# A change to a kernel

A Trainium2 kernel in raw Bass. Each change is traced through the code before it is run; then its result is given, and at the end why.

## The inputs

From the reference program:

~~~python
D_MODEL = 1024
BATCH = 1
SEQ = 512
DEPTH = 2
DEC_BATCH = 1
DEC_SEQ = 256
PAST_LEN = 128
HEAD_DIM = 64
N_HEADS_A = 8
N_KV_A = 2
N_HEADS_B = 8
D_A = N_HEADS_A * HEAD_DIM
D_KV_A = N_KV_A * HEAD_DIM
D_B = N_HEADS_B * HEAD_DIM
D_MIX = D_A + D_B
D_IN = D_A + 2 * D_KV_A + 3 * D_B
WINDOW_A = 128
DILATION_PAIRS = ((128, 1), (512, 4), (2048, 16))
MEM_LEN = 256
N_HEADS_X = 4
HEAD_DIM_X = 128
D_X = N_HEADS_X * HEAD_DIM_X
D_FF = 2816
CONV_WIDTH = 3
ROPE_THETA = 10000.0
EPS = 1e-6
NEG = -1e30
kernel_name = 'hybrid_parallel_swa_dilated_encoder'
_drawn_inputs = setup_inputs
def setup_inputs(seed: int = 0) -> dict:
    key = jax.random.key(seed)
    ks = jax.random.split(key, 24)
    def nrm(k, shape, s):
        return jax.random.normal(k, shape, jnp.float32) * s
    def gain(k, shape):
        return 1.0 + 0.05 * jax.random.normal(k, shape, jnp.float32)
    return {
        'x_prompt': nrm(ks[0], (BATCH, SEQ, D_MODEL), 1.0),
        'x_sample': nrm(ks[1], (DEC_BATCH, DEC_SEQ, D_MODEL), 1.0),
        'mem_prompt': nrm(ks[2], (BATCH, MEM_LEN, D_MODEL), 1.0),
        'mem_sample': nrm(ks[3], (DEC_BATCH, MEM_LEN, D_MODEL), 1.0),
        'g_mix': gain(ks[4], (DEPTH, D_MODEL)),
        'w_in': nrm(ks[5], (DEPTH, D_MODEL, D_IN), D_MODEL ** -0.5),
        'sink_a': nrm(ks[6], (DEPTH, N_HEADS_A), 0.5),
        'g_out_a': gain(ks[7], (DEPTH, D_A)),
        'g_out_b': gain(ks[8], (DEPTH, D_B)),
        'w_out': nrm(ks[9], (DEPTH, D_MIX, D_MODEL), (2 * D_MIX) ** -0.5),
        'g_cross': gain(ks[10], (DEPTH, D_MODEL)),
        'g_mem': gain(ks[11], (DEPTH, D_MODEL)),
        'w_cq': nrm(ks[12], (DEPTH, D_MODEL, D_X), D_MODEL ** -0.5),
        'w_ckv': nrm(ks[13], (DEPTH, D_MODEL, 2 * D_X), D_MODEL ** -0.5),
        'w_co': nrm(ks[14], (DEPTH, D_X, D_MODEL), (2 * D_X) ** -0.5),
        'g_ffn': gain(ks[15], (DEPTH, D_MODEL)),
        'w_gu': nrm(ks[16], (DEPTH, D_MODEL, 2 * D_FF), D_MODEL ** -0.5),
        'conv_w': nrm(ks[17], (DEPTH, CONV_WIDTH, D_FF), CONV_WIDTH ** -0.5),
        'conv_b': nrm(ks[18], (DEPTH, D_FF), 0.02),
        'w_down': nrm(ks[19], (DEPTH, D_FF, D_MODEL), (2 * D_FF) ** -0.5),
        'g_final': gain(ks[20], (D_MODEL,)),
    }
def setup_inputs(seed=0):
    import zlib
    import numpy as np
    out = dict(_drawn_inputs(seed))
    spreads = {}
    factors = {'sink_a': 8.0, 'g_cross': 8.0, 'g_mem': 8.0, 'conv_b': 5.924}
    for name, (base, spread) in spreads.items():
        noise = np.random.default_rng([zlib.crc32(name.encode()), seed]).standard_normal(out[name].shape)
        drawn = base * np.exp(spread * noise) if base else spread * noise
        out[name] = __import__('jax').numpy.asarray(drawn.astype(out[name].dtype))
    for name, factor in factors.items():
        out[name] = (out[name] * factor).astype(out[name].dtype)
    return out
~~~

## The kernel

This version passes the check below. Parts that the changes do not touch are left out, as marked.

~~~python
from contextlib import ExitStack
from itertools import product
import numpy as np
import concourse.bass as bass
from concourse import mybir
F32, F32R, I32 = mybir.dt.float32, mybir.dt.float32r, mybir.dt.int32
ALU = mybir.AluOpType
ACT = mybir.ActivationFunctionType
P = 128
DEPTH = 2
D = 1024
KD = D // P
SEQ, DEC_SEQ, MEM = 512, 256, 256
TOK = SEQ + DEC_SEQ
HALF = TOK // 2
NT = TOK // P
MTOK = 2 * MEM
NM = MTOK // P
HD = 64
HA, HB, HX, HDX = 8, 8, 4, 128
DA = HA * HD
FF = 2816
NF = FF // P
GROUPS = [8, 8, 6]
TILE = 1024
EPS = 1e-6
NEG = -1e30
SCALE = HD ** -0.5
SCALE_X = HDX ** -0.5
WINDOW_A = 128
DILATION_PAIRS = ((128, 1), (512, 4), (2048, 16))
REGION = 9216
GROUP = {"A": 4, "B0": 4, "B1": 4, "X": 2}
STAGES = ("A", "B0", "B1", "X")
FIRST = 3
AHEAD = 3
SOONER = 12
PIECE = TILE // 4
OA = 28
EARLY = 15
OVER = 1
WAIT = 3
DOWN0 = 3 * NT
EARLIER = 2
CONV_COLS = 4 * NF
PR_SLOTS = 4
NORMS = ("mix", "cross", "ffn")
COLUMNS = NORMS + ("out",)
PARTS = ((0, 4), (4, 6))
UP_BEGUN = 3
def stream(t):
    return (0, SEQ) if t < SEQ // P else (SEQ, TOK)
def units(stage):
    out = []
    if stage == "X":
        for h0 in (0, 2):
            for t in range(NT):
                m0 = 0 if stream(t)[0] == 0 else MEM
                out += [(t, h0, m0, m0 + MEM), (t, h0 + 1, m0, m0 + MEM)]
        return out
    if stage == "A":
        for t, n in product(range(NT), range(HA)):
            s0, s1 = stream(t)
            out.append((t, n // 2 + (n % 2) * 4, max(s0, (t - 1) * P), min(s1, (t + 2) * P)))
        return out
    for t0, m, j, u in product(range(0, NT, 2), range(2), range(2), range(2)):
        out.append((t0 + j, 2 * m + u) + stream(t0 + j))
    return out
def paired_items(stages):
    pairs = [(stage, i) for stage in stages for i in range(0, len(units(stage)), 2)]
    steps = []
    for n in range(len(pairs) + 2):
        step = []
        two = [(pairs[n][0], pairs[n][1] + j) for j in range(2)] if n < len(pairs) else []
        back = [(pairs[n - 1][0], pairs[n - 1][1] + j) for j in range(2)] if 0 < n <= len(pairs) else []
        step += [("score",) + u for u in two]
        done = pairs[n - 2] if n > 1 else None
        full = None
        if done and (done[1] + 2) % GROUP[done[0]] == 0:
            full = (done[0], done[1] // GROUP[done[0]])
            step.append(("take",) + full)
        step += [("softmax",) + u for u in two]
        step += [("t", "probs") + u for u in back]
        step += [("exp",) + u for u in two]
        if full:
            step += [("t", "heads") + full, ("normalise",) + full]
        if two and two[0][0] == "A" and two[1][1] % GROUP["A"] == GROUP["A"] - 1:
            step.append(("sink", "A", two[1][1] // GROUP["A"]))
        if full and full[0] == "B1" and full[1] % 2:
            step += [("square", "ob1", full[1] - 1), ("square", "ob1", full[1])]
        if back and back[1][1] % GROUP[back[1][0]] == GROUP[back[1][0]] - 1:
            step.append(("values", back[1][0], back[1][1] // GROUP[back[1][0]]))
        steps.append(step)
    return steps
def beside(step, side):
    at = [n for n, it in enumerate(step) if it[:2] == ("t", "heads")] or \
        [n for n, it in enumerate(step) if it[0] in ("value", "values")] or [len(step)]
    first = len(side)
    if at[0] < len(step) and step[at[0]][0] == "t":
        first = 2 if len(side) > 3 else 1
    return step[:at[0]] + flat(side[:first]) + step[at[0]:] + flat(side[first:])
def attention_items(stage, lag_t=2, lag_pv=3):
    us = [(stage, i) for i in range(len(units(stage)))]
    steps = []
    for n in range(len(us) + lag_pv + 1):
        step = []
        if n < len(us):
            step.append(("score",) + us[n])
        i = us[n - lag_pv - 1][1] if n > lag_pv else 0
        full = ("gather", stage, i // GROUP[stage]) if n > lag_pv and (i + 1) % GROUP[stage] == 0 else None
# ... lines 111 to 114 left out
        if full:
            step += [full, ("normalise",) + full[1:]]
        if n < len(us):
            step.append(("exp",) + us[n])
        if 0 <= n - lag_pv < len(us):
            step.append(("value",) + us[n - lag_pv])
        steps.append(step)
    return steps
def probs_slot_before(stage, i):
    us = [(s, j) for s in ("A", "B0", "B1") for j in range(len(units(s)))] if stage != "X" else \
        [(stage, j) for j in range(len(units(stage)))]
    n = us.index((stage, i)) - PR_SLOTS
    return us[n] if n >= 0 else None
def keys_landed(stage, i):
    return (units(stage)[i][3] - 1) // (2 * P)
def qkv_items(stage):
    out = []
    pend = []
    for c in range(3):
        for k in range(KD):
            for p in range(3):
                out.append([("qkv", stage, c, k, p)])
                if k == KD - 1:
                    out[-1].append(("raw", stage, c, p))
            if pend:
                out[-1] += pend.pop(0)
        turned = c < 2 or stage == "A"
        pend = [[("prep", stage, c, 0)], [("prep", stage, c, 1)], [("prep", stage, c, 2)]]
        if turned:
            pend[1].append(("t", "qk", stage, c, 0))
            pend[2].append(("t", "qk", stage, c, 1))
            pend.append([("t", "qk", stage, c, 2)])
    return out + pend
def sums_items(what, c):
    return [("square", what, t, c) for t in range(NT)]
def turn_items(what, k):
    return [("t", what, k, part) for part in range(len(PARTS))]
STATS, TURNED = range(2)
def first_half_out():
    out = []
    for c in (1, 0):
        for r in range(NT // 2):
            out += [[("outa", c, r, k)] for k in range(KD // 2)]
            out[-1] += [("keep", t) if c else ("add", "outa", c, t) for t in (2 * r, 2 * r + 1)]
    return out
def beside_first_dilated(third, oa):
    out = [third[5 * i:5 * i + 5] for i in range(len(third) // 5)]
    for i, item in enumerate(oa):
        out[i].append(item)
    for k, step in zip(range(KD // 2), out[-KD // 2:]):
        for part, item in enumerate(turn_items("out", k)):
            step.insert(3 + 2 * part, [item])
    out[-1] += third[len(third) // 5 * 5:] + [[("unspill", 0)]]
    return out
def beside_second_dilated():
    dense = first_half_out()
    out = [dense[i:i + 2] for i in range(0, len(dense), 2)]
    out[2].insert(0, [("memload", b, TURNED) for b in range(2)])
    turn = turn_items("out", KD // 2) + turn_items("out", KD // 2 + 1)
    for i, item in enumerate(turn):
        out[3 + 2 * i].insert(1, [item])
    for b in range(2):
        out[7 + b].append([("scale", "mem", b)])
    for t in range(NT):
        out[5 + t].append([("square", "ob0", t)])
    return out
def mem_keys():
    out = []
    for h in range(HX):
        for k in range(0, KD, 2):
            out.append([("memk", h, k)])
        out[-1].append(("split", "kx", h))
    return out
def mem_values():
    out = []
    for c in range(2):
        for k in range(KD):
            out.append([("memv", c, k)])
        out[-1] += [("split", "vx", 2 * c), ("split", "vx", 2 * c + 1)]
    return out
def first_heads_out():
    out = []
    for c in range(2):
        for r in range(NT // 2):
            out += [[("coa", c, r, 0)], [("coa", c, r, 1)]]
            out[-1] += [("add", "coa", c, 2 * r), ("add", "coa", c, 2 * r + 1)]
    return out
def weave(main, side):
    out, done = [], 0
    for i, step in enumerate(main):
        want = (i + 1) * len(side) // len(main)
        out += beside(step, side[done:want])
        done = want
    return out
def beside_each(steps, sides):
    out = []
    for i, step in enumerate(steps):
        out += beside(step, sides[i] if i < len(sides) else [])
    return out
def flat(steps):
    return [x for s in steps for x in s]
def spread(late, steps, apart):
    out = []
    for i, step in enumerate(steps):
        if i % apart == 0 and i // apart < len(late):
            out.append(late[i // apart])
        out.append(step)
    return out
def first_block():
    gate, up = ([("gu", u, k) for k in range(KD)] for u in range(2))
    turn = {k: turn_items("ffn", k) for k in range(3, KD)}
    sums = sums_items("ffn", 1)
    out = gate[:1] + turn[3] + gate[1:2] + turn[4] + gate[2:4] + turn[5] + sums[:2]
    out += up[:2] + turn[6] + sums[2:4] + gate[4:5] + up[2:3] + turn[7] + sums[4:] + [("rstd", "ffn")]
    return out + gate[5:] + up[3:] + turn_items("row", 0)
def plan_layer():
# ... lines 231 to 242 left out
    for c in range(2):
        items += flat(first[:3 * KD])
        first = first[3 * KD:]
        items += [("square", "mem", 2 * c), ("square", "mem", 2 * c + 1)]
        if c == 0:
            items += [("memload", 2, STATS), ("memload", 3, STATS)]
    items += flat(first[:-4]) + first[-4]
    items += flat(second[:EARLY])
    items += first[-3][1:]
    side = [second[EARLY], first[-3][:1] + second[EARLY + 1]]
    side += [second[EARLY + 2], first[-2] + second[EARLY + 3], second[EARLY + 4], first[-1] + second[EARLY + 5]]
    side += second[EARLY + 6:]
    for part in range(4):
        side[12 + 3 * part].append(("rstd", "mem", part))
    steps = paired_items(("A", "B0", "B1"))
    a, b = len(units("A")) // 2 + OVER, (len(units("A")) + len(units("B0"))) // 2 + OVER
    items += weave(steps[:a], side[:-3] + spread(side[-3:], third[:SOONER], 3))
    oa = [[("square", "oa", t)] for t in range(NT)] + [[("rstd", "oa", part)] for part in range(4)]
    items += beside_each(steps[a:b], beside_first_dilated(third[SOONER:], oa))
    items += beside_each(steps[b:-1], beside_second_dilated())
    last = steps[-1]
    turn = [("t", "mem", b, half) for b in range(NM) for half in range(2)]
    side = [last[1:] + [("memload", 2, TURNED)], turn[2:3], turn_items("out", 6)]
    side += [turn_items("out", 7) + [("rstd", "ob"), ("unspill", 1), ("memload", 3, TURNED)]]
    side += [turn[3:4] + [("scale", "mem", 2)], turn[4:5], [turn[5], ("scale", "mem", 3), turn[6]], turn[7:]]
    items += last[:1] + turn[:2]
    for step, (k, half) in zip(side, product(range(KD // 2, KD), range(2))):
        items += [("out", 0, k, half)]
        if k == KD - 1:
            items += [("add", "out", 0, t) for t in range(3 * half, 3 * half + 3)]
        items += step
    turn = [[]] + [turn_items("cross", k) for k in range(4)] + [[("part", t) for t in range(NT)]]
    for step, (k, half) in zip(turn + [[]] * 2, product(range(KD // 2, KD), range(2))):
        items += [("out", 1, k, half)]
        if k == KD - 1:
            items += [("add", "out", 1, t) for t in range(3 * half, 3 * half + 3)]
        items += step
    side = mem_values()
    items += flat(side[:FIRST])
    items += weave([turn_items("cross", k) for k in range(4, KD)], side[FIRST:])
    items += sums_items("cross", 0) + sums_items("cross", 1) + [("rstd", "cross")]
    items += flat(mem_keys())
    q = [[("crossq", h, k)] for h in range(HX) for k in range(KD)]
    for h in range(HX):
        q[h * KD + KD - 1].append(("split", "qx", h))
    steps = attention_items("X")
    items += flat(q[:2 * KD + AHEAD])
# ... lines 290 to 293 left out
        for i, (k, half) in enumerate(product(range(HX // 2, HX), range(2))):
# ... lines 295 to 303 left out
S_BANK, O_BANK, T_BANK = 3, 5, 6
KEY_BANKS = (4, 5, 2, 3)
def out_bank(stage, g):
    return 2 if stage == "X" and g % 2 == 1 else O_BANK
def q_banks(h):
    return (2, S_BANK) if h == 1 else (0, 1)
# ... lines 310 to 340 left out
        self.number, self.total, self.before, self.acc = {}, {}, {}, {}
# ... lines 342 to 354 left out
    def upto(self, kind, item):
        i = self.items.index(item)
        return sum(x[0] == kind for x in self.items[:i])
def trunk_kernel(nc, x_in, mem_in, weights, gains, gain_cols, sinks, conv, tables, masks, eye, x_hbm, out, totals):
    plan = Plan()
    number, total = plan.number, plan.total
    TPL = weights.shape[0] // DEPTH
    PRE = TPL - 2 * NF - NF
    with ExitStack() as ctx:
        def sb(name, shape, dt=F32):
            return ctx.enter_context(nc.sbuf_tensor(name, shape, dt))
        def sem(name):
            return ctx.enter_context(nc.semaphore(name))
        X = sb("x_residual", [P, NT, D])
        XT = sb("x_turned", [P, 2, KD * TOK], F32R)
        W_IN = sb("w_landed_tile", [P, 2, TILE])
        W_HI = sb("w_hi", [P, 2, TILE], F32R)
        W_LO = sb("w_lo", [P, 2, TILE], F32R)
        R = sb("regions", [P, 2, REGION], F32R)
        SCR = sb("scratch", [P, 3 * TILE])
        G = sb("gain", [P, D])
        GC = sb("gain_columns", [P, (DEPTH + 1) * len(COLUMNS) * KD])
        GL = sb("gain_columns_of_layer", [P, len(COLUMNS) * KD])
        with nc.sbuf_tensor("rows", [P, NT * 512], F32) as FROWS:
            pass
        PL = sb("probs_turned_low", [P, NT * 512], F32R)
        NRS = sb("minus_scaled_rstd", [P, NT])
        PR = sb("probs", [P, PR_SLOTS, 512])
        PT = sb("probs_turned", [P, 4 * 512], F32R)
        ROT = sb("rope_tables", [P, 2, SEQ // P, HD])
        MASK_A = sb("mask_a", [P, 3 * P])
        MASK_B = sb("mask_b", [P, 2 * SEQ - P])
        EYE = sb("eye", [P, P])
        CONV = sb("conv", [P, CONV_COLS])
        SINKS = sb("sinks", [P, DEPTH * HA])
        SINK = sb("sink", [P, HA])
        ST = sb("sums", [P, 34])
        JUNK = sb("squares_unused", [P, 256])
        SV = sb("mean_squares", [P, 34])
        SI = sb("halved_bits", [P, 34], I32)
        RS = sb("rstd", [P, 34])
        SN = sb("newton", [P, 34])
        NB = sb("minus_maxima", [P, 16])
        ZERO = sb("zero", [P, 1])
        FIRSTS = sb("table_of_layer", [P, 1])
        DEN = sb("denominators", [P, 16])
        SD = sb("max_minus_sink", [P, 4])
        SE = sb("sink_exp", [P, 4])
        RD = sb("reciprocals", [P, 16])
        PS = ctx.enter_context(nc.psum_tensor("ps", [P, 8, 512], F32))
# ... lines 405 to 430 left out
        exp_done = sem("exp_done")
# ... lines 432 to 437 left out
        maxed = sem("maxed")
# ... lines 439 to 447 left out
        dve_step = sem("dve_step")
# ... lines 449 to 457 left out
        HIT, LOT = 0, 1
# ... lines 459 to 478 left out
        ROWS = FROWS[:, 0:2 * TOK].rearrange("p (b n) -> p b n", b=2)
        RSROW = FROWS[:, 2 * TOK:3 * TOK]
        part = FROWS[:, :].rearrange("p (t n) -> p t n", t=NT)
        def pt(stage, s):
            low = R[:, 1, 0:2048] if stage == "B1" else PL[:, 0:2048]
            return (low if s else PT[:, :]).rearrange("p (v b n) -> p v b n", v=2, b=4)
        pt_x = PT[:, :].rearrange("p (i s n) -> p i s n", i=2, s=2)
        def heads(stage):
            return SCR[:, 2048:2560] if stage == "B1" else FROWS[:, 2048:2560]
        oa_squares = FROWS[:, 2560:3072]
        stat = [FROWS[:, i * D:(i + 1) * D] for i in range(2)]
        def scr(n):
            return SCR[:, n * TILE:(n + 1) * TILE]
# ... lines 492 to 497 left out
        def sum_column(it):
            what, t = it[1:3]
            first = {"mem": 2 * NT, "ob0": NT, "ob1": 16 + NT, "oa": OA}.get(what, 0)
            return first + t + (16 if it[3:] == (1,) else 0)
        def mem_slot(l, b, use):
            slot = b % 2 if use == STATS else b % 3
            if slot == 0:
                return 0, 16 * (4 * l + (2 if use == TURNED else 0) + (b > 0) + 1)
            if slot == 1:
                return 1, 16 * (3 * l + (b // 2 + 1 if use == STATS else 3))
            return 2, 16 * (l + 1)
        def prep_index(it):
            return it[2] * 3 + it[3]
        def t_bank(it):
            return T_BANK + (number[it]) % 2
# ... lines 513 to 564 left out
        def gain_column(it):
            col = COLUMNS.index(it[1]) * KD + it[2]
            return GL[:, col:col + 1]
        def added_before(l, c, t):
            return DOWN0 + (6 * l - 2 + c) * NT + t + 1
        def attn_bank(stage, g):
            if stage == "X":
                bank = PS[:, out_bank(stage, g), :].rearrange("p (u s c) -> p u s c", u=GROUP[stage], s=2)
                return [bank[:, :, s] for s in range(2)]
            bank = PS[:, t_bank(("t", "heads", stage, g)), :].rearrange("p (n v s c) -> p n v s c", n=2, v=2, s=2)
            return [bank[:, :, :, s] for s in range(2)]
        def attn_out(stage, g):
            t = units(stage)[g * GROUP[stage]][0]
            if stage == "A":
                heads = X[:, t, 0:512].rearrange("p (v h c) -> p h v c", v=2, h=4)
                return heads[:, 2 * (g % 2):2 * (g % 2) + 2]
            if stage == "X":
                return ox[:, t, (g // NT) * 256:(g // NT) * 256 + 256].rearrange("p (u c) -> p u c", u=GROUP[stage])
            at = (512 if stage == "B0" else 768) + g % 2 * 128
            return X[:, t:t + 2, at:at + 128].rearrange("p t (u c) -> p t u c", u=2)
        def halves(row):
            return row.rearrange("p (a n) -> p a n", a=2)
        def split_views(what, n):
            if what == "kx":
                return [region("X", "k")[s][:, n, :] for s in range(2)], PS[:, KEY_BANKS[n], :]
            if what == "qx":
                first = q_banks(n)[0]
                return ([halves(region("X", "q")[s][:, n, :]) for s in range(2)], PS[:, first:first + 2, 0:HALF])
            c, i = n // 2, n % 2
            v = region("X", "v")[:, 2 * i:2 * i + 2, 2 * c:2 * c + 2]
            return ([v[:, :, :, s, :] for s in range(2)],
                    PS[:, n, :].rearrange("p (j h n) -> p j h n", j=2, h=2))
        def wait_apart(eng, *waits):
            waits = [(semaphore, value if isinstance(value, int) else eng.to_reg(value)) for semaphore, value in waits]
            eng.wait_ge(const_landed, 16 * 2)
            for semaphore, value in waits:
                eng.wait_ge(semaphore, value)
        def rows_of(t):
            return out[t * P:(t + 2) * P, :].rearrange("(a p) n -> p a n", a=2)
        block = ctx.enter_context(nc.Block())
        @block.sync
        def _(sp):
# ... lines 607 to 621 left out
            for t in range(0, NT, 2):
                sp.wait_ge(scaled, DEPTH * total["scale"] + t + 2)
                sp.dma_start(rows_of(t)[:, :, 512:D], X[:, t:t + 2, 512:D]).then_inc(out_landed[0], 16)
            sp.wait_ge(out_landed[0], 16 * NT // 2)
        @block.gpsimd
        def _(pool):
# ... lines 628 to 638 left out
            for t in range(NT):
                pool.wait_ge(act_step, DEPTH * total["square"] + t + 1)
                nc.gpsimd.tensor_tensor(X[:, t, 0:512], X[:, t, 0:512], G[:, 0:512],
                                        ALU.mult).then_inc(halves_made, 1)
        @block.tensor
        def _(pe):
            tile_at = [0]
            state = {}
            def at(l, it):
                return l * total[it[0]] + number[it]
# ... lines 649 to 669 left out
            def begin_tile(index):
                pe.wait_ge(w_split, index + 1)
                state["begin"] = True
            def mm(dst, lhsT, rhs, start, stop):
                ins = pe.matmul(dst, lhsT, rhs, start=start, stop=stop, skip_group_check=True)
                if state.pop("begin", False):
                    ins.then_inc(w_begun, 1)
                return ins
            def acts_first(dst, act, w_slot, w_cols, start, stop):
                mm(dst, act[0], W_HI[:, w_slot, w_cols], start, False)
                mm(dst, act[0], W_LO[:, w_slot, w_cols], False, False)
                return mm(dst, act[1], W_HI[:, w_slot, w_cols], False, stop)
            def weights_first(dst, act, w_slot, w_cols, start, stop):
                for d, a in zip(dst, act):
                    mm(d, W_HI[:, w_slot, w_cols], a[0], start, False)
                    mm(d, W_HI[:, w_slot, w_cols], a[1], False, False)
                for d, a in zip(dst, act):
                    ins = mm(d, W_LO[:, w_slot, w_cols], a[0], False, stop)
                return ins
            def do(l, it):
                kind = it[0]
                if kind == "t":
                    free(l, it, t_bank(it))
                    what = it[1]
                    if what == "out":
                        k, last = it[2], PARTS[it[3]][1] - 1
                        group = ("A", 2 * last + 1) if k < 4 else (("B0", "B1")[k // 2 - 2], last // 2 * 2 + k % 2)
                        pe.wait_ge(normalised, at(l, ("normalise",) + group))
                    elif what == "mem":
                        pe.wait_ge(scaled, at(l, ("scale", what, it[2])))
                    elif what == "mix":
                        t0, t1 = PARTS[it[3]]
# ... lines 702 to 712 left out
                    elif what == "ox":
                        pe.wait_ge(normalised, at(l, ("normalise", "X", it[3] * NT + it[2])))
                    elif what == "heads":
                        pe.wait_ge(taken, at(l, ("take",) + it[2:]))
# ... lines 717 to 753 left out
                elif kind == "memv":
# ... lines 755 to 759 left out
                    if c == 0 and k == 0:
                        pe.wait_ge(lo_done, at(l, ("t", "mem", NM - 1, 1)))
                    for b in range(NM):
                        bank = 2 * c + b // 2
# ... lines 764 to 771 left out
                elif kind == "crossq":
# ... lines 773 to 784 left out
                    if h == 0:
                        pe.wait_ge(lo_done, at(l, ("t", "cross", k, 1)))
                    ins = weights_first([PS[:, b, 0:HALF] for b in (first, second)],
                                        [[xt[s][:, k, h0:h0 + HALF] for s in range(2)] for h0 in (0, HALF)],
# ... lines 789 to 909 left out
                elif kind == "value":
# ... lines 911 to 928 left out
                    if i % group == group - 1:
                        ins.then_inc(valued, 1)
            def hidden_block(l, g_first, j, b, last_turned=None):
                n = l * NF + g_first + j
                for u in range(2):
# ... lines 934 to 962 left out
            def last_down_chunk(l, chunk, first_tile, g_first):
                def part(j, t):
                    for k in (2 * j, 2 * j + 1):
                        ins = acts_first(PS[:, t, :], [hid[s][:, k * TOK + t * P:k * TOK + (t + 1) * P]
                                                       for s in range(2)],
                                         (j + 1) % 2, slice((k % 2) * 512, (k % 2) * 512 + 512), k == 0, k == 5)
                    return ins
# ... lines 970 to 977 left out
                for t in range(NT):
                    part(2, t).then_inc(down_ready, 1)
                    if t + NT // 2 < NT:
                        part(1, t + NT // 2)
# ... lines 982 to 1009 left out
        def _(act):
            total_steps = total["square"]
            steps = [0]
            def at(l, it):
                return l * total[it[0]] + number[it]
            def own(l, ins):
                ins.then_inc(act_step, 1)
                steps[0] += 1
                act.wait_ge(act_step, l * total_steps + steps[0])
# ... lines 1019 to 1022 left out
            def residual_square(t, c):
                half = slice(512 * c, 512 * c + 512)
                return nc.scalar.activation(scr(2)[:, half], X[:, t, half], ACT.Square,
                                            accum_out=ST[:, 16 * c + t:16 * c + t + 1])
            def load_gain(l):
                act.wait_ge(scaled, l * total["scale"])
                act.dma_start(G[:, :], gains[bass.ds(l, 1), :].broadcast_to([P, D])) \
                    .then_inc(gain_landed, 16)
            def do(l, it):
# ... lines 1032 to 1037 left out
                elif kind == "square":
# ... lines 1039 to 1044 left out
                    else:
                        if what == "oa":
                            c = slice(0, 512)
                            junk = oa_squares
                            act.wait_ge(normalised, at(l, ("normalise", "A", 2 * t + 1)))
                        elif what in ("ob0", "ob1"):
                            stage = "B" + what[2]
                            c = slice(512, 768) if what == "ob0" else slice(768, D)
                            act.wait_ge(normalised, at(l, ("normalise", stage, t // 2 * 2 + 1)))
                        else:
                            c = slice(512 * it[3], 512 * it[3] + 512)
                            act.wait_ge(added, at(l, ("add", "out" if what == "cross" else "co", it[3], t)))
                        src = X[:, t, c]
                        if what == "ffn":
# ... lines 1059 to 1067 left out
                elif kind == "t" and it[1] in COLUMNS:
# ... lines 1069 to 1072 left out
                    (hi, _), src = t_dst(it)
                    nc.scalar.activation(hi, src, ACT.Copy, scale=gain_column(it)).then_inc(hi_done, 1)
                elif kind == "take":
                    act.wait_ge(heads_out, at(l, it))
                    nc.scalar.copy(heads(it[1]), PS[:, O_BANK, :]).then_inc(taken, 1)
                elif kind == "t" and it[1] == "heads":
                    _, _, stage, g = it
# ... lines 1080 to 1090 left out
                elif kind == "unspill":
                    half = it[1]
                    c = slice(512 * half, 512 * half + 512)
                    act.wait_ge(turned, at(l, ("t", "out", 4 * half + 3, 1)))
                    act.dma_start(X[:, :, c], x_hbm[:, :, c]).then_inc(x_back[half], 16)
                elif kind == "gain":
                    load_gain(l)
                elif kind == "memload":
# ... lines 1099 to 1101 left out
                    elif use == TURNED and b == 0:
                        act.wait_ge(prepped, l * total["prep"] + total["prep"])
                        act.wait_ge(lo_done, at(l, ("t", "qk", "B1", 1, 2)))
                    elif use == TURNED and b == 2:
                        act.wait_ge(turned, at(l, ("t", "heads", "B1", len(units("B1")) // GROUP["B1"] - 1)))
                    elif use == TURNED and b == 3:
                        act.wait_ge(turned, at(l, ("t", "mem", 0, 1)))
                    slot, count = mem_slot(l, b, use)
                    act.dma_start(stat[slot] if use == STATS else scr(slot), mem_in[b * P:(b + 1) * P, :]).then_inc(mem_landed[slot], 16)
                elif kind == "raw":
# ... lines 1112 to 1117 left out
                    for j in range(2):
                        half = slice(256 * j, 256 * j + 256)
                        ins = nc.scalar.activation(raw[p][:, half], PS[:, p, half], ACT.Copy,
                                                   scale=RS[:, 2 * p + j:2 * p + j + 1])
                    ins.then_inc(raw_done, 1)
                elif kind == "prep":
                    _, stage, c, p = it
                    if c == 2:
                        act.wait_ge(raw_done, at(l, ("raw", stage, c, p)))
                        first = P if stage == "A" else 0
                        src = raw[p].rearrange("p (j n) -> p j n", j=2)[:, :, first:256]
                        nc.scalar.copy(region(stage, "v")[:, 2 * p:2 * p + 2, :, HIT],
                                       src.rearrange("p j (h c) -> p j h c", c=HD)).then_inc(v_hi, 1)
                elif kind == "exp":
                    _, stage, i = it
                    t, h, k0, k1 = units(stage)[i]
                    col = i % 16
                    act.wait_ge(maxed, at(l, it))
                    p = PR[:, i % PR_SLOTS, 0:k1 - k0]
                    nc.scalar.activation(p, p, ACT.Exp, bias=NB[:, col:col + 1], scale=-1.0,
                                         accum_out=DEN[:, col:col + 1]).then_inc(exp_done, 1)
                elif kind == "sink":
                    act.wait_ge(sink_diff, at(l, it))
                    nc.scalar.activation(SE[:, :], SD[:, :], ACT.Exp, scale=-1.0).then_inc(sink_done, 1)
                elif kind == "gather":
                    _, stage, g = it
                    act.wait_ge(valued, at(l, it))
                    nc.scalar.copy(attn_out(stage, g), attn_bank(stage, g)[0]).then_inc(half_out, 1)
                elif kind == "keep":
# ... lines 1147 to 1150 left out
                    nc.scalar.activation(part[:, t, :], PS[:, 1 + t % 2, :], ACT.Copy,
                                         scale=RS[:, OA + t:OA + t + 1]).then_inc(kept, 1)
                elif kind == "split":
                    _, what, n = it
# ... lines 1155 to 1161 left out
                def hidden(n, j, b):
                    act.wait_ge(conv_done, 2 * n + 2)
                    nc.scalar.activation(gelu[b], gate[b], ACT.Gelu).then_inc(gelu_done, 1)
                    act.wait_ge(hid_made, n + 3)
                    nc.scalar.copy(hid[HIT][:, bass.ds(j * TOK, TOK)], gelu[b]).then_inc(hid_hi, 1)
# ... lines 1167 to 1182 left out
            for t in range(NT):
                act.wait_ge(rs_ready, 2 * DEPTH + (1 if t < EARLIER else 2))
                nc.scalar.activation(X[:, t, 0:512], X[:, t, 0:512], ACT.Copy,
                                     scale=RS[:, t:t + 1]).then_inc(halves_scaled, 1)
                if t % 2:
                    act.wait_ge(halves_scaled, t + 1)
# ... lines 1189 to 1191 left out
        def _(dve):
            total_steps = totals.get("dve", 1)
            steps = [0]
            def at(l, it):
                return l * total[it[0]] + number[it]
            def own(l, ins):
                ins.then_inc(dve_step, 1)
                steps[0] += 1
                dve.wait_ge(dve_step, l * total_steps + steps[0])
            def rstd(l, first, n, width, parts=range(4)):
                c = slice(first, first + n)
                v, y, z, h = SV[:, c], RS[:, c], SN[:, c], SI[:, c]
                for part in parts:
                    if part == 0:
                        own(l, nc.vector.tensor_scalar(v, ST[:, c], 1.0 / width, EPS, ALU.mult, ALU.add))
                        own(l, nc.vector.tensor_scalar(h, v.bitcast(I32), 1, None, ALU.logical_shift_right))
                        own(l, nc.vector.tensor_scalar(y.bitcast(I32), h, -1, 0x5F3759DF, ALU.mult, ALU.add))
                    else:
                        own(l, nc.vector.scalar_tensor_tensor(z, y, -0.5, v, ALU.mult, ALU.mult))
                        own(l, nc.vector.tensor_tensor(z, z, y, ALU.mult))
                        own(l, nc.vector.scalar_tensor_tensor(y, z, 1.5, y, ALU.add, ALU.mult))
            def do(l, it):
                kind = it[0]
                if kind == "rstd":
                    what = it[1]
                    dve.wait_ge(act_step, l * total["square"] + squares(it))
                    if what in ("mix", "cross", "ffn", "ob"):
                        first = NT if what == "ob" else 0
# ... lines 1220 to 1278 left out
                        def table(a, d0, d1):
                            return a[:, t4:t4 + 2, d0:d1].unsqueeze(2).broadcast_to([P, 2, heads, d1 - d0])
# ... lines 1281 to 1290 left out
                    if c == 2:
                        dve.wait_ge(v_hi, l * 9 + 3 * STAGES.index(stage) + p + 1)
                        hi, lo = [region(stage, "v")[:, 2 * p:2 * p + 2, :, s] for s in range(2)]
                        ins = nc.vector.tensor_tensor(lo, src[:, :, first:256].rearrange("p j (h c) -> p j h c", c=HD),
                                                      hi.bitcast(F32), ALU.subtract)
                    ins.then_inc(prepped, 1)
                elif kind == "softmax":
                    _, stage, i = it
                    t, h, k0, k1 = units(stage)[i]
                    col = i % 16
                    waits = [(scored, at(l, ("score", stage, i)))]
                    if probs_slot_before(stage, i):
                        waits.append((turned, at(l, ("t", "probs") + probs_slot_before(stage, i))))
                    wait_apart(dve, *waits)
                    scale, least = -SCALE, -3.0 * NEG
                    if stage == "A":
                        mask = MASK_A[:, k0 - (t - 1) * P:k1 - (t - 1) * P]
                        least = SINK[:, i % HA:i % HA + 1]
                    elif stage == "X":
                        mask, scale = ZERO[:, 0:1].broadcast_to([P, k1 - k0]), NRS[:, t:t + 1]
                    else:
                        mask = MASK_B[:, k0 - t * P + SEQ - P:k1 - t * P + SEQ - P]
                    nc.vector.tensor_tensor_reduce(PR[:, i % PR_SLOTS, 0:k1 - k0], PS[:, S_BANK + i % 2, 0:k1 - k0],
                                                   mask, scale, least, ALU.add, ALU.min,
                                                   NB[:, col:col + 1]).then_inc(maxed, 1)
                elif kind == "sink":
                    g = it[2]
# ... lines 1318 to 1320 left out
                                            ALU.subtract).then_inc(sink_diff, 1)
                elif kind == "gather":
                    _, stage, g = it
                    dve.wait_ge(half_out, at(l, it))
                    dst = attn_out(stage, g)
                    nc.vector.tensor_tensor(dst, attn_bank(stage, g)[1], dst, ALU.add).then_inc(out_read, 1)
                elif kind == "normalise":
                    _, stage, g = it
                    group = GROUP[stage]
                    c = (g * group) % 16
                    dve.wait_ge(exp_done, at(l, ("softmax", stage, (g + 1) * group - 1)))
                    if stage == "A":
                        dve.wait_ge(sink_done, at(l, ("sink", stage, g)))
                        own(l, nc.vector.tensor_tensor(DEN[:, c:c + 4], DEN[:, c:c + 4], SE[:, :], ALU.add))
                    own(l, nc.vector.reciprocal(RD[:, c:c + group], DEN[:, c:c + group]))
                    dst = attn_out(stage, g)
                    per = RD[:, c:c + group]
                    if stage == "X":
                        dve.wait_ge(out_read, at(l, ("gather", stage, g)))
                    else:
                        dve.wait_ge(lo_done, at(l, ("t", "heads", stage, g)))
                        per = per.rearrange("p (n v) -> p n v", v=2)
                    nc.vector.tensor_tensor(dst, dst, per.unsqueeze(len(dst.shape) - 1).broadcast_to(list(dst.shape)),
# ... lines 1344 to 1349 left out
                elif kind == "add":
# ... lines 1351 to 1356 left out
                    elif which == "out":
                        dve.wait_ge(parted, at(l, ("part", t)))
                    dve.wait_ge(acc_ready, l * total["acc"] + plan.acc[it])
                    if which in ("outa", "out"):
# ... lines 1361 to 1366 left out
                elif kind == "part":
# ... lines 1368 to 1371 left out
                    dve.wait_ge(kept, at(l, ("keep", t)))
                    nc.vector.tensor_tensor(x, x, part[:, t, :], ALU.add).then_inc(parted, 1)
            def squares(it):
                i = plan.items.index(it)
                return sum(x[0] == "square" for x in plan.items[:i])
# ... lines 1377 to 1379 left out
            def columns(l):
                nc.vector.tensor_copy(GL[:, :], GC[:, bass.ds(l * len(COLUMNS) * KD, len(COLUMNS) * KD)]) \
                    .then_inc(cols_ready, 1)
                dve.wait_ge(cols_ready, l + 1)
# ... lines 1384 to 1393 left out
                    def w(i):
                        return CONV[:, bass.ds(jj * 4 + i, 1)]
# ... lines 1396 to 1420 left out
                def down(chunk, c, tiles=range(NT)):
                    for t in tiles:
                        dve.wait_ge(down_ready, chunk * NT + t + 1)
                        x = X[:, t, bass.ds(c * 512, 512)]
                        nc.vector.tensor_tensor(x, PS[:, t, :], x, ALU.add).then_inc(down_added, 1)
# ... lines 1426 to 1440 left out
            def last_rstd(t0, t1):
                dve.wait_ge(act_step, DEPTH * total["square"] + NT + t1)
                own(DEPTH, nc.vector.tensor_tensor(ST[:, t0:t1], ST[:, t0:t1], ST[:, 16 + t0:16 + t1], ALU.add))
                rstd(DEPTH, t0, t1 - t0, D)
                dve.sem_inc(rs_ready, 1)
            def last_scale(t0, t1):
                for t in range(t0, t1):
                    nc.vector.scalar_tensor_tensor(X[:, t, 512:D], X[:, t, 512:D], RS[:, t:t + 1], G[:, 512:D],
                                                   ALU.mult, ALU.mult).then_inc(scaled, 1)
# ... lines 1450 to 1461 left out
    def put(w, k0, nk, cols):
        block = w[k0 * P:(k0 + nk) * P][:, cols]
        tiles.append(block.reshape(nk, P, -1).transpose(1, 0, 2).reshape(P, TILE))
# ... lines 1465 to 1496 left out
def rope_tables():
    inv = 1.0 / (np.float32(10000.0) ** (np.arange(0, HD, 2, dtype=np.float32) / np.float32(HD)))
    ang = np.arange(SEQ, dtype=np.float32)[:, None] * inv[None, :].astype(np.float32)
    c, s = np.cos(ang), np.sin(ang)
    both = np.stack([np.concatenate([c, c], 1), np.concatenate([-s, s], 1)]).astype(np.float32)
    return np.ascontiguousarray(both.reshape(2, SEQ // P, P, HD).transpose(2, 0, 1, 3))
def mask_strips():
    p = np.arange(P)[:, None]
    ja = np.arange(3 * P)[None, :] - P
    a = np.where(np.abs(ja - p) <= WINDOW_A, 0.0, NEG)
    jb = np.arange(2 * SEQ - P)[None, :] - (SEQ - P)
    d = np.abs(jb - p)
    count = sum(((d % r == 0) & (d <= w // 2)).astype(np.float64) for w, r in DILATION_PAIRS)
    b = np.where(count > 0, np.log(np.maximum(count, 1)) / SCALE, NEG)
    return np.concatenate([a, b], 1).astype(np.float32)
def build(make, arrays):
    totals = {}
    for _ in range(2):
        nc = make()
        args = {n: nc.dram_tensor(n + "_dram", a.shape, F32, kind="ExternalInput").ap() for n, a in arrays.items()}
        x_hbm = nc.dram_tensor("x_hbm", (P, NT, D), F32, kind="Internal").ap()
        out = nc.dram_tensor("out", (TOK, D), F32, kind="ExternalOutput").ap()
        trunk_kernel(nc, args["x_in"], args["mem_in"], args["weights"], args["gains"], args["gain_cols"], args["sinks"],
                     args["conv"], args["tables"], args["masks"], args["eye"], x_hbm, out, totals)
    return nc
# ... lines 1522 to 1541 left out
def kernel(**inputs):
    from concourse import bacc
    from concourse.bass_utils import run_bass_kernel_spmd
    arrays = {n: np.ascontiguousarray(a) for n, a in lay_out({n: np.asarray(a) for n, a in inputs.items()}).items()}
    nc = build(lambda: bacc.Bacc("TRN2", target_bir_lowering=False, num_devices=1, dynamic_dma_scratch_size=1024), arrays)
    r = run_bass_kernel_spmd(nc, [{n + "_dram": a for n, a in arrays.items()}], core_ids=[0])
    y = r.results[0]["out"]
    return y[None, 0:SEQ], y[None, SEQ:TOK]
~~~

## The check

Each version is built for the chip and then run in the instruction-level simulator with its race detector on. The run must end, and the outputs must be finite and agree with the reference within bounds. A version can fail by a data race, a semaphore race, a deadlock, NaN or inf, wrong values, a read of memory that it has not written, or a refusal by the build. The simulator fills memory that was never written with NaN and refuses most reads of bytes that still belong to an earlier tile.

## Change 1, to the kernel above

~~~diff
--- before.py
+++ after.py
@@ -69,6 +69,7 @@
 def paired_items(stages):
     pairs = [(stage, i) for stage in stages for i in range(0, len(units(stage)), 2)]
     steps = []
+    last = None
     for n in range(len(pairs) + 2):
         step = []
         two = [(pairs[n][0], pairs[n][1] + j) for j in range(2)] if n < len(pairs) else []
@@ -81,17 +82,26 @@
             step.append(("take",) + full)
         step += [("softmax",) + u for u in two]
         step += [("t", "probs") + u for u in back]
-        step += [("exp",) + u for u in two]
-        if full:
-            step += [("t", "heads") + full, ("normalise",) + full]
-        if two and two[0][0] == "A" and two[1][1] % GROUP["A"] == GROUP["A"] - 1:
-            step.append(("sink", "A", two[1][1] // GROUP["A"]))
-        if full and full[0] == "B1" and full[1] % 2:
-            step += [("square", "ob1", full[1] - 1), ("square", "ob1", full[1])]
+        exps = [("exp",) + u for u in two]
+        step += (exps[:1] + [("t", "heads") + full] + exps[1:]) if full else exps
+        if two == [("A", 2), ("A", 3)]:
+            step.append(("sink", "A", 0))
+        if last:
+            step += normalised_items(last)
+        last = full
         if back and back[1][1] % GROUP[back[1][0]] == GROUP[back[1][0]] - 1:
             step.append(("values", back[1][0], back[1][1] // GROUP[back[1][0]]))
         steps.append(step)
+    steps[-1] += normalised_items(last)
     return steps
+def normalised_items(group):
+    stage, g = group
+    out = [("normalise", stage, g)]
+    if stage == "A" and g + 1 < len(units("A")) // GROUP["A"]:
+        out.append(("sink", "A", g + 1))
+    if stage == "B1" and g % 2:
+        out += [("square", "ob1", g - 1), ("square", "ob1", g)]
+    return out
 def beside(step, side):
     at = [n for n, it in enumerate(step) if it[:2] == ("t", "heads")] or \
         [n for n, it in enumerate(step) if it[0] in ("value", "values")] or [len(step)]
@@ -128,6 +138,7 @@
 def keys_landed(stage, i):
     return (units(stage)[i][3] - 1) // (2 * P)
 def qkv_items(stage):
+    apart = {"A": 1, "B0": 3, "B1": 4}[stage]
     out = []
     pend = []
     for c in range(3):
@@ -136,8 +147,8 @@
                 out.append([("qkv", stage, c, k, p)])
                 if k == KD - 1:
                     out[-1].append(("raw", stage, c, p))
-            if pend:
-                out[-1] += pend.pop(0)
+                if pend and (3 * k + p) % apart == 0:
+                    out[-1] += pend.pop(0)
         turned = c < 2 or stage == "A"
         pend = [[("prep", stage, c, 0)], [("prep", stage, c, 1)], [("prep", stage, c, 2)]]
         if turned:
@@ -173,6 +184,8 @@
     turn = turn_items("out", KD // 2) + turn_items("out", KD // 2 + 1)
     for i, item in enumerate(turn):
         out[3 + 2 * i].insert(1, [item])
+    for part in range(4):
+        out[part].append([("rstd", "mem", part)])
     for b in range(2):
         out[7 + b].append([("scale", "mem", b)])
     for t in range(NT):
@@ -252,8 +265,6 @@
     side = [second[EARLY], first[-3][:1] + second[EARLY + 1]]
     side += [second[EARLY + 2], first[-2] + second[EARLY + 3], second[EARLY + 4], first[-1] + second[EARLY + 5]]
     side += second[EARLY + 6:]
-    for part in range(4):
-        side[12 + 3 * part].append(("rstd", "mem", part))
     steps = paired_items(("A", "B0", "B1"))
     a, b = len(units("A")) // 2 + OVER, (len(units("A")) + len(units("B0"))) // 2 + OVER
     items += weave(steps[:a], side[:-3] + spread(side[-3:], third[:SOONER], 3))
@@ -262,17 +273,18 @@
     items += beside_each(steps[b:-1], beside_second_dilated())
     last = steps[-1]
     turn = [("t", "mem", b, half) for b in range(NM) for half in range(2)]
-    side = [last[1:] + [("memload", 2, TURNED)], turn[2:3], turn_items("out", 6)]
-    side += [turn_items("out", 7) + [("rstd", "ob"), ("unspill", 1), ("memload", 3, TURNED)]]
-    side += [turn[3:4] + [("scale", "mem", 2)], turn[4:5], [turn[5], ("scale", "mem", 3), turn[6]], turn[7:]]
+    side = [last[1:] + [("memload", 2, TURNED), ("memload", 3, TURNED)], turn[2:3], turn_items("out", 6), turn[3:4]]
+    side += [turn_items("out", 7) + [("rstd", "ob"), ("unspill", 1)]]
+    side += [[("scale", "mem", 2), turn[4]], turn[5:6], []]
     items += last[:1] + turn[:2]
     for step, (k, half) in zip(side, product(range(KD // 2, KD), range(2))):
         items += [("out", 0, k, half)]
         if k == KD - 1:
             items += [("add", "out", 0, t) for t in range(3 * half, 3 * half + 3)]
         items += step
-    turn = [[]] + [turn_items("cross", k) for k in range(4)] + [[("part", t) for t in range(NT)]]
-    for step, (k, half) in zip(turn + [[]] * 2, product(range(KD // 2, KD), range(2))):
+    side = [[("scale", "mem", 3), turn[6]], turn[7:]] + [turn_items("cross", k) for k in range(4)]
+    side[5] = side[5] + [("part", t) for t in range(NT)]
+    for step, (k, half) in zip(side + [[]] * 2, product(range(KD // 2, KD), range(2))):
         items += [("out", 1, k, half)]
         if k == KD - 1:
             items += [("add", "out", 1, t) for t in range(3 * half, 3 * half + 3)]
~~~

### Trace

1. The hunks, in order.
- `paired_items`: `("t","heads")` moves between the two `exp` items. `normalise` (with `sink` and the `ob1` squares) moves one step later, through `last` and `normalised_items`. Touches DEN, RD, SE, SD, NB, X, `heads(...)`, T banks 6 and 7, and `normalised`, `sink_diff`, `sink_done`, `lo_done`.
- `qkv_items`: `pend` is popped inside the `p` loop at spacing 1, 3 or 4. Touches raw, the T banks, `prepped`.
- `beside_second_dilated` and `plan_layer`: `("rstd","mem",part)` moves from the A steps to `out[0..3]`. Touches ST, SV, RS, SI, SN.
- `plan_layer`, last steps: `memload 3`, `t mem`, `scale mem`, `t out 7`, `rstd ob`, `unspill 1`, `t cross` and `part` are reshuffled. Touches SCR, X, `mem_landed`, `x_back`, T banks.

2. Step numbers. There are 24 + 12 + 12 = 48 pairs, so n runs 0..49. A group g is pairs 2g and 2g+1. `take` and `t heads` fall at n = 2g+3, `normalise` now at 2g+4. `last` is used before `last = full`, so it holds the previous step's group. At n = 49, `full` is B1 group 5 and `last` entering is None, as n = 48 has an even `done` pair. After the loop `steps[-1] += normalised_items(last)` gives (B1, 5). Every group is normalised once and `last` is never None there.

3. Do the sinks keep their order? Sink 0 is at n = 1 (`two == [("A",2),("A",3)]`), after both softmaxes. Sink g+1 is at 2g+4; its units 4g+4..4g+7 had their softmax by 2g+3. SD: DVE overwrites it in sink g+1 after normalise g, which held `dve.wait_ge(sink_done, at(l, ("sink", stage, g)))`, so ACT has read it. SE: ACT writes it for g+1 after `sink_diff`, which DVE raises after the `own` add that reads SE. For g = 11 no sink 12 is made. Order holds; the sink lines left out in part cannot be read.

4. Can a later normalise find DEN, RD or NB overwritten? The columns are `i % 16`. Group g's columns return with unit 4g+16 at n = 2g+8, four steps after normalise at 2g+4. Exp waits `maxed`, raised by a DVE softmax issued after normalise g, whose reads of DEN ended under `own` waits. At the change of stage: A group 11 has columns 12..15 and is normalised at 26; B0 unit 12 comes at n = 30. A group 8, columns 0..3, is normalised at 20; B0 unit 0 comes at 24. Closed.

5. Does `exp_done` still count rightly? Normalise waits for the ordinal of the softmax of its last unit; exps keep the order of softmaxes though an item stands between them. That unit lies at least two steps back.

6. Could the exp split deadlock? `beside` puts side items before `t heads`, so they now precede the second exp on ACT. ACT then waits for PE's heads transpose. PE, before it, does the scores, the `t probs` of the previous pair and side items; none of these needs this step's second exp, whose transposes come in step n+1. DVE waits on `exp_done` only for a later normalise. In the lines shown, each wait points to an earlier item of the one plan. `free` is left out, so its T bank waits cannot be read; T items still come from that plan's numbering.

7. Is `heads` overwritten early? The next take is two steps on, and ACT passes its own `t heads` item first. Normalise reads X, not `heads`, and follows `dve.wait_ge(lo_done, at(l, ("t", "heads", stage, g)))`. Take B0 group 5 is at 37 in FROWS 2048:2560; `keep` 4 writes the same columns at step 42, also on ACT, after that `t heads`. Closed.

8. Do readers of normalised data still follow it? `square oa t` is at step 25+t and needs A group 2t+1, at 4t+6: t = 0 gives 6 against 25, t = 5 gives 26 against 30. `t out 4` and 5 stand at 40, 42, 44, 46; B0 group 5 is at 38. `square ob0` starts at 42. `ob1` squares follow their normalise in the list. The `t out` of k 0..3 come in steps 33..36, after 26.

9. `qkv_items`. For A, entries k=0 p=0,1,2 and k=1 p=0 pop all four. B0 pops at 0,3,6,9 of the next 24; B1 at 0,4,8,12. The next `raw` is at entries 21..23, so raw[p] is prepped and transposed long before its rewrite, as the list orders it. The inner order prep 0, prep 1 + t 0, prep 2 + t 1, t 2 stays. The tail stays: A ends with four, B0 and B1 with three, so `first[-4]`, `first[-3][1:]` and `side[-3:]` still fit. B1's c = 1 last turn is entry 60, index 48 after SOONER, step 25 + 9 = 34; B1's first score is at 36. Its c = 0 turn at entry 28 falls at step 28, after A's last values at 24.

10. Does rstd mem come before its use, with intact sums? `sum_column` gives mem columns 12..15; ob0 has 6..11, ob1 22..27, oa 28..33, mix 0..5 and 16..21. None of those writers touches 12..15 during the longer wait. Parts 0..3 fall at steps 37..40; `scale mem 0` is in `out[7]`, step 44. `squares(it)` is recounted from the list, and DVE's `own` total comes from the first build. `out` has 12 entries, one for each of steps 37..48.

11. The last steps. `last` is [take B1 5, t heads, normalise, square, square]; no score, probs or exp exists there, so `last[:1]` is take as needed. `memload 2` waits for the turned heads of B1 group 5 before filling SCR 2048. `memload 3` uses slot 0, `act.wait_ge(turned, at(l, ("t", "mem", 0, 1)))`, and `turn[:2]` precedes it. Its count, 16·(4l+4), follows 4l+3 of mem 0, landed before the scale and transpose it waits on: no mixed DMA increments.

12. Orders there: t mem 0,0 to 3,1 stay ascending. `scale 2` precedes turn[4], `scale 3` precedes turn[6]. `t out 6` follows (out,0,5,0), `t out 7` follows (out,0,6,0), ahead of (out,0,7,0). `rstd ob` follows the last `ob1` squares and precedes `add out 0` at k = 7. `unspill 1` keeps its wait on `t out 7`, part 1. `part` stays at index 5, before `add out 1`. `memv` waits on `("t","mem",NM-1,1)`, still earlier. `t cross` 0..3 come after out 1 k=4; the destinations of `t mem` and `t cross` (`t_dst`) are left out and not judged. Squares of cross, which may use scr(2), come well after t mem 2.

13. Legality. No new operand or instruction is made; only order changes. T bank reuse and qkv bank waits sit in left-out lines keyed on the plan.

14. Weighing. No printed line gives a fault. The riskiest new access is the early `memload 3` into scr(0), closed by the wait on `turned` for `("t","mem",0,1)`; next is SE between normalise g and sink g+1, closed by DVE order and `sink_diff`. The forecast is a pass, with the left-out slot and bank waits as the remaining doubt.

Verdict before the run: it passes the check (chance of passing: 86 in 100).

### Result

The version failed with a data race.

~~~text
RaceCondition: Single-core race (core 0)
READ(denominators) without proper synchronization with prior op WRITE(denominators) which is Activation instruction #322, but this READ is only synchronized with Activation instructions through #321.
Prior Instruction I-13087 : ACT Activation wait:S[maxed]>=73 out=[dt.float32@probs_set:[[2048, 128], [1, 512]], dt.float32@denominators_set:[[16, 128], [1, 1]]] in=[dt.float32@probs_set:[[2048, 128], [1, 512]], dt.float32@minus_maxima_set:[[16, 128], [1, 1]], -1, 0] func=ActivationFunctionType.Exp  update:S[exp_done]++1
Current Instruction I-16041 : DVE Reciprocal wait:S[exp_done]>=68 out=[dt.float32@reciprocals_set:[[16, 128], [1, 4]]] in=[dt.float32@denominators_set:[[16, 128], [1, 4]]]  update:S[dve_step]++1
~~~

## Trying a fix

ACT's Exp waits `maxed` >= 73; DVE's Reciprocal waits `exp_done` >= 68. A has 48 units and B0 24, so 73 is B1 unit 0 and 68 is B0 unit 19, the end of group 4. Both use DEN column 0: `col = i % 16` restarts at B1, while B0 units 16 to 23 hold columns 0 to 7. The delayed `step += normalised_items(last)` puts group 4's normalise in step 36, after B1 unit 0's exp; formerly it stood in step 35. Group 5, step 38, collides likewise with B1 units 4 and 5. Trace step 4 checked only A to B0. Columns must continue across B0 to B1 in softmax, exp and normalise. Shifting B1 by 8 does that and keeps the later normalise, whereas moving two normalises back would undo part of the change.

~~~diff
--- before.py
+++ after.py
@@ -95,4 +95,6 @@
     steps[-1] += normalised_items(last)
     return steps
+def unit_column(stage, i):
+    return (i + (8 if stage == "B1" else 0)) % 16
 def normalised_items(group):
     stage, g = group
@@ -1144,5 +1146,5 @@
                     _, stage, i = it
                     t, h, k0, k1 = units(stage)[i]
-                    col = i % 16
+                    col = unit_column(stage, i)
                     act.wait_ge(maxed, at(l, it))
                     p = PR[:, i % PR_SLOTS, 0:k1 - k0]
@@ -1310,5 +1312,5 @@
                     _, stage, i = it
                     t, h, k0, k1 = units(stage)[i]
-                    col = i % 16
+                    col = unit_column(stage, i)
                     waits = [(scored, at(l, ("score", stage, i)))]
                     if probs_slot_before(stage, i):
@@ -1340,5 +1342,5 @@
                     _, stage, g = it
                     group = GROUP[stage]
-                    c = (g * group) % 16
+                    c = unit_column(stage, g * group)
                     dve.wait_ge(exp_done, at(l, ("softmax", stage, (g + 1) * group - 1)))
                     if stage == "A":
~~~

B1 unit 0 now takes column 8, last held by B0 group 2, normalised in step 32. Columns 0 to 7 return in step 40, after B0 groups 4 and 5 in steps 36 and 38. The shift is a multiple of four, so no slice wraps, and A and X keep their columns. No semaphore count or space total changes. The remaining doubt is a left-out reader of these columns, or a second fault in the reshuffled later steps, which this run never reached. Chance of passing: 85 in 100.

The patched version passed the check.

The run confirms that continuing the columns from B0 into B1 ends the race, and no second fault showed in the later steps; the patched version was not run on a chip. The patch cures the fault, adds no wait and gives up no part of the change. The forecast's "Columns 0 to 7 return in step 40" is false: B1 writes two columns a step, so columns 0 to 3 return in steps 40 and 41, and columns 4 to 7 in steps 42 and 43.

## Why change 1 failed

A write that waits only for a semaphore is ordered after what the other engine had finished when it raised that semaphore, not after what that engine does next. The Trainium skill's architecture page says that engines run in parallel and synchronize only through semaphores, so a chip could divide by B1's sum.

Before the change, DVE passed the group's normalise, with its `own` wait on the reciprocal, ahead of the softmax whose `maxed` releases the exp that reuses the column.

The trace in hindsight. Step 4 went wrong. It said "Group g's columns return with unit 4g+16 at n = 2g+8, four steps after normalise at 2g+4" and tested the change of stage only from A to B0, where the length of A, a multiple of 16, lets the columns run on. For B0, 24 % 16 = 8, so at B1 they return early. Putting B0 group 4 in `c = (g * group) % 16`, and then setting the step of its normalise against the step of B1's first pair, would have shown it. The item order softmax, exp, normalise within a step then shows the exp released first.

The step's argument that exp follows a softmax issued after normalise g held at this crossing in the kernel before the change, and the change took it away. Step 14's claim that no printed line gives a fault falls with it. Step 5's count of `exp_done` was right.

To carry over. When a reader of a rotating slot is moved later, recompute the reuse distance at every change of stage, since an index that restarts shortens it wherever the stage's length is not a multiple of the slot count. Compare the step of the moved read with the step of the next write and their order within it.
